# A change to a kernel

A Trainium2 kernel in raw Bass. Each change is traced through the code before it is run; then its result is given, and at the end why.

## The inputs

From the reference program:

~~~python
D_MODEL = 1024
BATCH = 1
SEQ = 128
DEPTH = 2
DEC_BATCH = 1
DEC_SEQ = 256
PAST_LEN = 128
GRID_W = 64
NA_HEADS = 8
NA_HEAD_DIM = 64
NA_WIDTH = NA_HEADS * NA_HEAD_DIM
WIN_R = 8
WIN_C = 16
NA_QB = WIN_C
NA_KBW = 2 * WIN_C
CTX_QBLOCK = 128
NEG_INF = -1e30
RET_HEADS = 4
RET_DK = 64
RET_DV = 128
RET_QK_WIDTH = RET_HEADS * RET_DK
RET_V_WIDTH = RET_HEADS * RET_DV
RET_CHUNK = 64
RET_GN_EPS = 1e-5
ROPE_BASE = 10000.0
RWKV_HEADS = 8
RWKV_N = 64
RWKV_WIDTH = RWKV_HEADS * RWKV_N
RWKV_LORA_W = 64
RWKV_LORA_A = 64
RWKV_LORA_G = 128
RWKV_DECAY_SCALE = 0.606531
RWKV_GN_EPS = 64e-5
RWKV_SIZES = (RWKV_WIDTH, RWKV_WIDTH, RWKV_WIDTH, RWKV_LORA_W, RWKV_LORA_W, RWKV_LORA_A, RWKV_LORA_A, RWKV_LORA_G)
RWKV_SHIFT_WIDTH = 3 * RWKV_WIDTH + 2 * RWKV_LORA_W + 2 * RWKV_LORA_A + RWKV_LORA_G
N_BRANCH = 3
BRANCH_WIDTH = 512
P_IN = 3 * NA_WIDTH + 2 * RET_QK_WIDTH + 2 * RET_V_WIDTH + RWKV_SHIFT_WIDTH + N_BRANCH * D_MODEL
PEER_HEADS = 8
PEER_NKEYS = 128
~~~

The reference program's inputs, by name, type and shape:

~~~text
x_prompt: float32 [1, 128, 1024]
x_sample: float32 [1, 256, 1024]
cache_na_k: float32 [1, 2, 8, 128, 64]
cache_na_v: float32 [1, 2, 8, 128, 64]
state_ret: float32 [1, 2, 2, 4, 64, 128]
state_rwkv: float32 [1, 2, 2, 8, 64, 64]
c: float32 [1, 1024]
c_ctx: float32 [1024]
w_mod: float32 [2, 1024, 6144]
b_mod: float32 [2, 6144]
w_in: float32 [2, 1024, 8064]
na_rpb: float32 [2, 8, 15, 31]
ret_decay_logit: float32 [2, 2, 4]
ret_gn_w: float32 [2, 512]
ret_gn_b: float32 [2, 512]
rwkv_mu: float32 [2, 1920]
rwkv_w0: float32 [2, 2, 512]
rwkv_w_up: float32 [2, 2, 64, 512]
rwkv_a0: float32 [2, 2, 512]
rwkv_a_up: float32 [2, 2, 64, 512]
rwkv_g_up: float32 [2, 128, 512]
rwkv_k_k: float32 [2, 512]
rwkv_k_a: float32 [2, 512]
rwkv_r_k: float32 [2, 8, 64]
rwkv_gn_w: float32 [2, 512]
rwkv_gn_b: float32 [2, 512]
w_br: float32 [2, 3, 512, 1024]
w_out: float32 [2, 1024, 1024]
ln_a_g: float32 [2, 1024]
ln_a_b: float32 [2, 1024]
ln_f_g: float32 [2, 1024]
ln_f_b: float32 [2, 1024]
peer_wq: float32 [2, 1024, 1024]
peer_keys: float32 [2, 8, 2, 128, 64]
peer_u: float32 [2, 16384, 1024]
peer_v: float32 [2, 16384, 1024]
~~~

## The kernel

This version passes the check below. Parts that the changes do not touch are left out, as marked.

~~~python
from contextlib import ExitStack
import numpy as np
import concourse.bass as bass
from concourse import mybir
ALU = mybir.AluOpType
ACT = mybir.ActivationFunctionType
F32 = mybir.dt.float32
U32 = mybir.dt.uint32
BF16 = mybir.dt.bfloat16
X_AXIS = mybir.AxisListType.X
P = 128
D = 1024
KT = D // P
DEPTH = 2
NT = 3
T = NT * P
# ... lines 17 to 19 left out
HN = 8
# ... lines 21 to 33 left out
Q_NA, K_NA, V_NA, Q_RT, K_RT, V_RT, G_RT, R_RW, K_RW, V_RW, W_RW, A_RW, GL_RW = (
    0, 4, 8, 12, 14, 16, 20, 24, 28, 32, 36, 37, 38)
NZ = 39
# ... lines 37 to 45 left out
def shape_constants():
    p = np.arange(P)
    parts = {}
    parts["ident"] = np.eye(P)
# ... lines 50 to 80 left out
    parts["before"] = np.concatenate([s < t, s > t], 1)
# ... lines 82 to 101 left out
def per_mix(tag):
    nt = TILES[tag]
    p, s = int(tag == "p"), int(tag == "s")
    steps = 2 * nt
    n = {"normed": 2 * nt, "norm_T": 4 * nt, "h_ready": 4 * nt, "proj": NZ, "z_act": (NZ + 1) // 2, "z_dve": NZ // 2,
         "bias_in": 16 * 33 * s, "bias_turned": 2 * s, "bias_ready": 2 * s, "na_in": 32 * s, "na_T": 2 * p + 3 * s,
         "na_tok": 2 * p + 3 * s, "na_out": 4, "stored": 112 * p, "decay_in": 144 * p, "ret_in": 64 * s, "ret_swap": s,
         "ret_T": 2, "ret_tok": 2, "ret_kleft": p, "ret_qdec": s, "ret_head": 6 * s, "ret_o": nt, "ret_S": 2 * p,
         "ret_states": 2 * p, "ret_normed": nt, "ret_oT": nt, "ret_exp": 2, "ret_affine": nt,
         "rw_tanh_root": 2, "rw_shift": 15, "rw_in": 48, "rw_state_in": 64 * s, "rw_state": steps + s, "rw_out": p,
         "rw_vtok": 1 if p else 2}
    for name in ("na_scores", "na_biased", "na_max", "na_exp", "na_prob", "na_turned", "na_PT", "na_values"):
        n[name] = HN * nt
    for name in ("ret_rope", "ret_scores", "ret_att", "ret_ln", "ret_lg", "ret_sig", "ret_done", "rw_norm", "rw_ready", "rw_gl", "rw_turn", "rw_O", "rw_OT", "rw_bonus", "rw_gate", "rw_affine",
                 "rw_done"):
        n[name] = 1
    for name in ("rw_sq", "rw_sums", "rw_sig", "rw_lora", "rw_L", "rw_exp", "rw_prep", "keys_turned", "keys_act"):
        n[name] = 2
    for name, each in (("rw_pairs", 3), ("rw_masked", 2), ("rw_tok", 2), ("rw_M", 12), ("rw_T", 12), ("rw_XY", 12),
                       ("rw_Tc", 10), ("rw_XYp", 10), ("rw_rhs", 1), ("rw_rhsc", 1), ("rw_alpha", 2), ("rw_alphac", 2),
                       ("rw_o", 1), ("rw_S", 1)):
        n[name] = each * steps
    for name in ("gate_spread", "gate_set"):
# ... lines 125 to 132 stand in the diff
    rows = P * nt
    n.update({"chosen": units, "final_tops": units, "final_exp": units, "u_used": rows, "v_used": rows, "strip": rows // 4 * s,
              "row_gelu": rows // GROUP, "row_w": rows // GROUP, "no_T": 4 * nt * s, "w_T": 4 * nt * s,
              "peer_res": 2 * nt, "lnf_in": 32, "x_done": nt})
    return n
GROUP = 16
UNITS = {"p": [(0, 0, 2), (0, 2, 2), (0, 4, 4)], "s": [(0, 0, 2), (0, 2, 2), (0, 4, 4), (1, 0, 4), (1, 4, 4)]}
UNIT_AT = {k: [P * t + TOPK * h0 for t, h0, _ in v] for k, v in UNITS.items()}
UNIT_BY = {("p", 0): [0, 12, 30], ("s", 0): [0, 16, 40, 70, 100], ("p", 1): [0, 12, 30], ("s", 1): [0, 30, 62, 122, 182]}
LEAD = {"p": 9, "s": 0}
ROWBUF = {("p", 0): 6, ("s", 0): 8, ("p", 1): 6, ("s", 1): 16}
# ... lines 144 to 149 stand in the diff
              "gate": (26, 26, 24), "branch": (26, 26, 12), "out": (26, 26, 8), "query": (26, 26, 16)},
        "s": {"norm": (-9, -9, 1), "proj": (-9, 50, 39), "ret": (50, 56, 2), "prep": (56, 59, 3), "scan": (59, 84, 24),
              "gate": (84, 114, 24), "branch": (114, 124, 12), "out": (124, 130, 8), "query": (130, 158, 16)},
        "p": {"norm": (0, 8, 1), "proj": (8, 130, 39), "ret": (130, 146, 2), "prep": (146, 160, 3), "scan": (160, 206, 12),
              "gate": (206, 251, 24), "branch": (251, 273, 12), "out": (273, 288, 8), "query": (288, 318, 16)}}
def build(nc, a, out):
    y_prompt, y_sample, new_na_k, new_na_v, new_state_ret, new_state_rwkv = out
    ctx = ExitStack()
    with ctx:
        def sb(name, shape, dt=F32):
            return ctx.enter_context(nc.sbuf_tensor(name, shape, dt))
        sems = {}
        def sem(name):
            if name not in sems:
                sems[name] = ctx.enter_context(nc.semaphore(name))
            return sems[name]
        const = sb("const", [P, WHERE["reverse"].start])
        X = sb("X", [P, NT, D])
        hT = sb("hT", [P, KT, T])
        gate = sb("gate", [P, 2, NSEQ, D])
        lnp = sb("lnp", [P, 2, D])
# ... lines 171 to 179 left out
        pair = [ctx.enter_context(nc.psum_tensor(f"pair{i}", [P, D], F32)) for i in range(3)]
        ps = [v[:, 512 * c:512 * (c + 1)] for v in pair for c in range(2)]
# ... lines 182 to 188 left out
        def before(tag, l, name):
            return l * (COUNT["p"][name] + COUNT["s"][name]) + (COUNT["p"][name] if tag == "s" else 0)
        ident = K("ident")
        block = ctx.enter_context(nc.Block())
        chain = {"dve": 0, "act": 0}
        def linker(eng, key):
            def link(ins):
                chain[key] += 1
                ins.then_inc(sem(key + "_chain"), 1)
                eng.wait_ge(sem(key + "_chain"), chain[key])
            return link
        turns = {"square_ready": 0, "root_ready": 0, "row_square": 0, "row_root": 0}
        def rsqrt(dve, link, ins, v, eps, op, asked="square_ready", given="root_ready"):
# ... lines 202 to 224 left out
        for tag_, l_ in MIXES[1:]:
# ... lines 226 to 250 left out
        def chunk_here(eng, kind, l, c):
            n = CHUNK_NO[kind, l, c]
            eng.wait_ge(sem(f"chunk_in{SLOT[n]}"), 16 * (TURN[n] + 1))
            _, k, w = chunk_source(kind, l, c)
            return slot(n, k, w)
        def chunk_released(eng, n):
            kind, l, c = SEQ[n]
            if kind == "mod":
                eng.wait_ge(sem("mod_mm"), 12 * l + c + 1)
            elif c < 10:
                eng.wait_ge(sem("proj"), before(kind, l, "proj") + min(4 * c + 4, NZ))
            elif c < 16:
                eng.wait_ge(sem("gate_mm"), before(kind, l, "gate_mm") + 4 * (c - 10) + 4)
            elif c < 19:
                eng.wait_ge(sem("branch_mm"), before(kind, l, "branch_mm") + 8 * (c - 16) + 8)
            elif c < 21:
                eng.wait_ge(sem("out_mm"), before(kind, l, "out_mm") + 2 * TILES[kind] + c - 20)
            else:
                eng.wait_ge(sem("query_mm"), before(kind, l, "query_mm") + 4 * (c - 21) + 4)
# ... lines 270 to 289 left out
        def pe_cond(pe):
            pe.wait_ge(sem("const_in"), 16)
            pe.wait_ge(sem("c_in"), 32)
            nc.tensor.transpose(ps[0][:, 0:16], crow[0:16, :], ident[0:16, 0:16]).then_inc(sem("cond"), 1)
# ... lines 294 to 305 left out
        def pe_par(pe, l):
            pe.wait_ge(sem(f"param_in{l}"), 176)
            nc.tensor.transpose(ps[4 + l][:, 0:NPAR + 48], prow[0:NPAR + 48, l, :], ident[0:NPAR + 48, 0:NPAR + 48])\
# ... lines 309 to 315 left out
        def pe_mod(pe):
            def head(g):
                l, c = divmod(g, 12)
# ... lines 319 to 350 left out
        def act_mod(act):
            for g in range(N_MOD):
# ... lines 353 to 355 left out
                nc.scalar.activation(mrow[:, g % 2, :], mod_bank(g), ACT.Copy).then_inc(sem("mod_row"), 1)
# ... lines 357 to 360 left out
        def dve_mod(dve):
            def out(g):
                l, c = divmod(g, 12)
# ... lines 364 to 387 left out
        def mix(tag, l, pump):
            nt = TILES[tag]
            t0 = FIRST[tag]
            sample = tag == "s"
            seq = t0
            T = P * nt
            STEP = 2 * nt
            NCH = 2 * nt
            tokens = slice(P * t0, P * t0 + T)
            nth = 2 * l + t0
            par = pars[:, l, :]
            def consts_here(eng):
                if nth == 0:
                    eng.wait_ge(sem("const_rest"), 16)
            def at(name, n):
                return before(tag, l, name) + n
            def mix_before(eng):
                if nth:
                    eng.wait_ge(sem("hrow"), at("hrow", 0))
            ZT = arena[:, 0:NZ * T].rearrange("p (z t) -> p z t", t=T)
            oT = arena[:, NZ * T:(NZ + 12) * T].rearrange("p (b z t) -> p b z t", b=3, t=T)
            TMP = (NZ + 12) * T
# ... lines 410 to 417 stand in the diff
            def dve_norm(dve, link):
                if l == 0:
                    dve.wait_ge(sem("x_in_" + tag), 16)
                mix_before(dve)
                for t in range(nt):
                    dve_norm_tile(dve, link, 0, t)
                pump("dve", "norm", 0)
            def pe_norm(pe, k):
                if k == 0:
                    mix_before(pe)
                for t in range(nt):
                    pe.wait_ge(sem("normed"), at("normed", nt * k + t + 1))
                    for hh in range(2):
                        q = 2 * t + hh
# ... lines 432 to 438 stand in the diff
                if k == 0:
                    mix_before(act)
                else:
                    act.wait_ge(sem("gate_mm"), at("gate_mm", 24))
                def evict(t):
                    for hh in range(2):
                        q = 2 * t + hh
                        act.wait_ge(sem("norm_T"), at("norm_T", 2 * nt * k + q + 1))
                        for i in range(4):
# ... lines 448 to 454 stand in the diff
                for t in range(nt):
                    if k:
                        pump("act", "out", 2 + 4 * t)
                    act_root(act, stat[:, 13:14])
                    if k:
                        act_root(act, stat[:, 13:14])
                    if t:
                        evict(t - 1)
                if k == 0:
                    pump("act", "norm", 0)
                    if nth == 0:
                        act.wait_ge(sem("mod_out"), 4)
                evict(nt - 1)
            def z_bank(z):
                return ps[4 + z % 2][:, 0:T]
            def z_out_wait(eng, z):
                eng.wait_ge(sem("z_dve" if z % 2 else "z_act"), at("z_dve" if z % 2 else "z_act", z // 2 + 1))
            def pe_proj(pe):
                pump("pe", "norm", 0)
                consts_here(pe)
                pe.wait_ge(sem("h_ready"), at("h_ready", 2 * nt))
                for z in range(NZ):
                    pump("pe", "proj", z)
                    c, j = divmod(z, 4)
# ... lines 479 to 486 left out
                    for k in range(KT):
                        ins = nc.tensor.matmul(z_bank(z), w[:, k, P * j:P * (j + 1)], hT[:, k, tokens],
# ... lines 489 to 492 left out
                    elif z >= NA_TILES:
                        pe_na_step(pe, z - NA_TILES)
            def act_proj(act):
                consts_here(act)
                for z in range(NZ):
                    pump("act", "proj", z)
                    if z % 2 == 0:
                        act.wait_ge(sem("proj"), at("proj", z + 1))
                        nc.scalar.activation(ZT[:, z, :], z_bank(z), ACT.Copy).then_inc(sem("z_act"), 1)
                    if z == NA_TILES - 1:
                        act_na_start(act)
                    elif z >= NA_TILES:
                        act_na_step(act, z - NA_TILES)
            def dve_proj(dve, link):
                consts_here(dve)
                for z in range(NZ):
                    pump("dve", "proj", z)
                    if z % 2:
                        dve.wait_ge(sem("proj"), at("proj", z + 1))
                        nc.vector.tensor_copy(ZT[:, z, :], z_bank(z)).then_inc(sem("z_dve"), 1)
# ... lines 513 to 521 left out
            NB = TMP
            if sample:
# ... lines 524 to 528 left out
                NV = NB + 5632
                ktok0 = None
            else:
                NV = NB + 512
                ktok0 = area(NB, 512)
                bias = ckin = cvin = ckT = reverse = None
            vtok = area(NV, 512 * nt, r="p (t f) -> p t f", t=nt)
            SW = 384 if sample else P
            Sx = [area(NV + 512 * nt + b * SW, SW) for b in range(2)]
            PT = [area(NV + 512 * nt + (2 + b) * SW, SW).rearrange("p (j q) -> p j q", q=P) for b in range(2)]
            NU = HN * nt
            NJ = SW // P
# ... lines 541 to 557 left out
            def z_ready(eng, tiles=NZ):
                eng.wait_ge(sem("z_act"), at("z_act", (tiles + 1) // 2))
                eng.wait_ge(sem("z_dve"), at("z_dve", tiles // 2))
# ... lines 561 to 574 left out
                            pool.dma_start(bias[64 * r:64 * r + 64, 2 * h + tq, :].rearrange("p (a b) -> p a b", a=4),
                                           bass.AP(rpb.tensor, src, [[1, 64], [31, 4], [1, 64]])).then_inc(sem("bias_in"), 16)
            def pool_na_out(pool):
                if sample:
                    return
                pool.wait_ge(sem("na_tok"), at("na_tok", 2))
                pool.dma_start(new_na_k[0, l].rearrange("h t d -> t h d"),
                               ktok0.rearrange("p (h d) -> p h d", h=HN)).then_inc(sem("stored"), 16)
                pool.dma_start(new_na_v[0, l].rearrange("h t d -> t h d"),
                               vtok[:, 0, :].rearrange("p (h d) -> p h d", h=HN)).then_inc(sem("stored"), 16)
            def pe_na_start(pe):
                z_ready(pe, NA_TILES)
                if sample:
                    pe.wait_ge(sem("bias_ready"), at("bias_ready", 2))
                    pe.wait_ge(sem("na_in"), at("na_in", 32))
                    for z in range(4):
                        ins = nc.tensor.transpose(ps[3][:, P * z:P * (z + 1)], ckin[:, P * z:P * (z + 1)], ident)
                    ins.then_inc(sem("na_T"), 1)
                for t in range(nt):
                    for z in range(4):
                        ins = nc.tensor.transpose(ps[1 + t][:, P * z:P * (z + 1)], ZT[:, V_NA + z, P * t:P * (t + 1)], ident)
# ... lines 596 to 613 stand in the diff
                if n == 0:
                    pe.wait_ge(sem("na_tok"), at("na_tok", 3 if sample else 2))
                if n < NU:
                    h, t = divmod(n, nt)
                    rows = slice(64 * (h % 2), 64 * (h % 2) + 64)
                    if n:
                        pe.wait_ge(sem("na_biased"), at("na_biased", n))
                    bank = ps[0]
                    q = ZT[rows, Q_NA + h // 2, P * t:P * (t + 1)]
                    ins = nc.tensor.matmul(bank[:, 0:T], q, ZT[rows, K_NA + h // 2, 0:T], start=True, stop=True)
# ... lines 624 to 638 stand in the diff
                    pe.wait_ge(sem("na_PT"), at("na_PT", m + 1))
                    if m % (2 * nt) == 0 and m:
                        pe.wait_ge(sem("na_out"), at("na_out", m // (2 * nt)))
                    dst = na_values_bank(h // 2)[64 * (h % 2):64 * (h % 2) + 64, P * t:P * (t + 1)]
                    cols = slice(64 * h, 64 * h + 64)
                    if sample:
                        for j, v in enumerate((vtok[:, 0, cols], vtok[:, 1, cols], cvin[:, cols])):
                            ins = nc.tensor.matmul(dst, v, PT[m % 2][:, j, :], start=(j == 0), stop=(j == 2))
# ... lines 647 to 652 stand in the diff
                if n < NU:
                    act.wait_ge(sem("na_max"), at("na_max", n + 1))
# ... lines 655 to 667 stand in the diff
                    act.wait_ge(sem("na_values"), at("na_values", 2 * nt * (z + 1)))
                    nc.scalar.activation(oT[:, 0, z, :], na_values_bank(z), ACT.Copy).then_inc(sem("na_out"), 1)
            def dve_na_step(dve, link, n):
                if n == 0 and sample:
                    dve.wait_ge(sem("bias_ready"), at("bias_ready", 2))
                if n < NU:
                    h, t = divmod(n, nt)
                    dve.wait_ge(sem("na_scores"), at("na_scores", n + 1))
                    if n >= 2:
                        dve.wait_ge(sem("na_turned"), at("na_turned", n - 1))
                    bank = ps[0]
                    s = Sx[n % 2]
                    if sample:
                        nc.vector.scalar_tensor_tensor(s[:, 0:256], bank[:, 0:256], DH ** -0.5, bias[:, 2 * h + t, :],
                                                       ALU.mult, ALU.add)
                        nc.vector.tensor_scalar(s[:, 256:384], bank[:, 256:384], DH ** -0.5, None, ALU.mult)\
                            .then_inc(sem("na_biased"), 1)
                    else:
                        nc.vector.tensor_scalar(s, bank[:, 0:P], DH ** -0.5, None, ALU.mult).then_inc(sem("na_biased"), 1)
                    dve.wait_ge(sem("na_biased"), at("na_biased", n + 1))
                    nc.vector.tensor_reduce(small[:, n:n + 1], s, X_AXIS, ALU.max, negate=True).then_inc(sem("na_max"), 1)
                m = n - 1
                if 0 <= m < NU:
                    dve.wait_ge(sem("na_exp"), at("na_exp", m + 1))
                    link(nc.vector.reciprocal(small[:, 48 + m:49 + m], small[:, 24 + m:25 + m]))
                    s = Sx[m % 2]
                    nc.vector.tensor_scalar(s, s, small[:, 48 + m:49 + m], None, ALU.mult).then_inc(sem("na_prob"), 1)
# ... lines 695 to 727 left out
                    return
                lg = a["ret_decay_logit"]
                pool.dma_start(nlg, bass.AP(lg.tensor, l * 8, [[0, P], [1, 8]])).then_inc(sem("decay_in"), 16)
                for q in range(2):
                    for d in range(2):
                        for z in range(2):
                            pool.dma_start(ncol[64 * q:64 * q + 64, 2 * d + z:2 * d + z + 1],
                                           bass.AP(lg.tensor, l * 8 + 4 * d + 2 * z + q, [[0, 64], [1, 1]]))\
                                .then_inc(sem("decay_in"), 16)
            def pool_ret_out(pool):
                if sample:
                    return
                pool.wait_ge(sem("ret_states"), at("ret_states", 2))
                pool.dma_start(new_state_ret[0, l].rearrange("d h k v -> k (d h) v"),
                               r_sout[0:64, :].rearrange("p (g v) -> p g v", g=8)).then_inc(sem("stored"), 16)
            def pe_ret(pe):
                pump("pe", "ret", 0)
                z_ready(pe)
                pe.wait_ge(sem("na_out"), at("na_out", 4))
                if sample:
# ... lines 748 to 753 stand in the diff
                    ins.then_inc(sem("ret_T"), 1)
                pe.wait_ge(sem("ret_rope"), at("ret_rope", 1))
                if not sample:
                    for z in range(2):
                        ins = nc.tensor.transpose(ps[3][:, P * z:P * (z + 1)], ZT[:, K_RT + z, 0:P], ident)
                    ins.then_inc(sem("ret_T"), 1)
                pe.wait_ge(sem("ret_tok"), at("ret_tok", 2))
                for h in range(RH):
                    rows = slice(64 * (h % 2), 64 * (h % 2) + 64)
                    q, k = ZT[rows, Q_RT + h // 2, :], ZT[rows, K_RT + h // 2, :]
                    if sample:
                        for j in range(2):
                            ins = nc.tensor.matmul(ps[h][:, 256 * j:256 * (j + 1)], k[:, P * j:P * (j + 1)], q,
                                                   start=True, stop=True)
                    else:
                        ins = nc.tensor.matmul(ps[4 * (h % 2)][:, P * (h // 2):P * (h // 2) + P], k, q, start=True, stop=True)
                ins.then_inc(sem("ret_scores"), 1)
                pump("pe", "ret", 1)
                pe.wait_ge(sem("ret_att"), at("ret_att", 1))
                if sample:
# ... lines 774 to 804 left out
                for t in range(nt):
                    pe.wait_ge(sem("ret_normed"), at("ret_normed", t + 1))
                    for h in range(RH):
                        ins = nc.tensor.transpose(ps[0 if t == 0 else 2][:, P * h:P * (h + 1)], r_on[:, t, P * h:P * (h + 1)],
                                                  ident)
                    ins.then_inc(sem("ret_oT"), 1)
            def act_ret(act, link):
# ... lines 812 to 816 left out
                for t in range(nt):
                    act.wait_ge(sem("ret_T"), at("ret_T", t + 1))
                    nc.scalar.activation(r_vtok[:, t, :], ps[2 + t][:, :], ACT.Copy).then_inc(sem("ret_tok"), 1)
                if not sample:
                    act.wait_ge(sem("ret_T"), at("ret_T", 2))
                    nc.scalar.activation(r_ktok, ps[3][:, 0:256], ACT.Copy).then_inc(sem("ret_tok"), 1)
# ... lines 823 to 844 left out
                nc.scalar.activation(r_sig, ZT[:, G_RT:G_RT + 4, :].rearrange("p z t -> p (z t)"), ACT.Sigmoid)\
# ... lines 846 to 849 left out
                if not sample:
                    for d in range(2):
                        act.wait_ge(sem("ret_S"), at("ret_S", d + 1))
                        nc.scalar.activation(r_sout[0:64, 512 * d:512 * (d + 1)], ps[2 + d][0:64, :], ACT.Copy)\
# ... lines 854 to 862 left out
            def dve_ret(dve, link):
# ... lines 864 to 866 left out
                kk = ZT[:, K_RT:K_RT + 2, :]
                if sample:
                    qk = ZT[:, Q_RT:Q_RT + 4, :]
# ... lines 870 to 888 left out
                if sample:
                    link(nc.vector.tensor_copy(last, r_mask[:, :, 0, :]))
                    q = ZT[:, Q_RT:Q_RT + 2, :]
# ... lines 892 to 915 left out
                g = ZT[:, G_RT:G_RT + 4, :].rearrange("p z t -> p (z t)")
# ... lines 917 to 945 left out
            r_, k_, v_ = ZT[:, R_RW:R_RW + 4, :], ZT[:, K_RW:K_RW + 4, :], ZT[:, V_RW:V_RW + 4, :]
# ... lines 947 to 951 left out
            def unit(i):
                if i >= 12:
                    col = TMP + 5 * ZW + 512 * (i - 12)
                elif i < FIT:
# ... lines 956 to 982 left out
            def dve_shift(dve, link, z):
                z_out_wait(dve, z)
                v = ZT[:, z, :]
# ... lines 986 to 1027 left out
            def pe_rwkv(pe):
# ... lines 1029 to 1035 left out
                for d in range(2):
# ... lines 1037 to 1040 left out
                    for z in range(4):
                        nc.tensor.matmul(half(2, z, T), a_up[rows, P * z:P * (z + 1)], ZT[rows, A_RW, :],
# ... lines 1043 to 1046 left out
                    for z in range(4):
                        ins = nc.tensor.matmul(half(0, z, T), w_up[rows, P * z:P * (z + 1)], ZT[rows, W_RW, :],
# ... lines 1049 to 1076 left out
                for z in range(4):
                    ins = nc.tensor.matmul(half(2, z, T), g_up[:, P * z:P * (z + 1)], ZT[:, GL_RW, :], start=True, stop=True)
# ... lines 1079 to 1151 left out
            def act_rwkv(act, link):
                pump("act", "prep", 0)
                act.wait_ge(sem("rw_shift"), at("rw_shift", 15))
                nc.scalar.activation(ZT[:, W_RW, :], ZT[:, W_RW, :], ACT.Tanh).then_inc(sem("rw_tanh_root"), 1)
# ... lines 1156 to 1174 left out
                nc.scalar.activation(ZT[:, GL_RW, :], ZT[:, GL_RW, :], ACT.Sigmoid).then_inc(sem("rw_gl"), 1)
                turned = 0
                for s in range(NS):
                    pump("act", "scan", LEVELS * s)
                    act.wait_ge(sem("rw_pairs"), at("rw_pairs", 3 * s + 1))
                    for d in range(2):
                        ins = nc.scalar.activation(u_A[:, 256 * d:256 * (d + 1)].rearrange("p (z t) -> p z t", z=4),
                                                   ps[d][:, :].rearrange("p (z x t) -> p z x t", z=4, x=2)[:, :, 0, :], ACT.Copy)
                    ins.then_inc(sem("rw_tok"), 1)
                    act.wait_ge(sem("rw_pairs"), at("rw_pairs", 3 * s + 3))
                    nc.scalar.activation(u_K, ps[4][:, :], ACT.Copy)
                    ins = nc.scalar.activation(u_B, ps[5][:, :], ACT.Copy)
                    V, swapped = V_AT[s]
                    if not swapped:
                        turned += 1
                        act.wait_ge(sem("rw_vtok"), at("rw_vtok", turned))
                        ins = nc.scalar.activation(V, ps[2][:, :], ACT.Copy)
                    ins.then_inc(sem("rw_tok"), 1)
                    for j in range(1, LEVELS):
                        pump("act", "scan", LEVELS * s + j)
                        for d in range(2):
                            g = slice(256 * d, 256 * (d + 1))
                            act.wait_ge(sem("rw_T"), at("rw_T", level(s, j, d)))
                            nc.scalar.activation(u_T[:, g], ps[(5, 3)[d]][:, g], ACT.Copy).then_inc(sem("rw_Tc"), 1)
                    act.wait_ge(sem("rw_M"), at("rw_M", level(s, LEVELS - 1, 1)))
                    act.wait_ge(sem("rw_rhs"), at("rw_rhs", s + 1))
                    nc.scalar.activation(u_A, ps[2][:, :], ACT.Copy).then_inc(sem("rw_rhsc"), 1)
                    for d in range(2):
                        g = slice(256 * d, 256 * (d + 1))
                        act.wait_ge(sem("rw_alpha"), at("rw_alpha", 2 * s + d + 1))
                        nc.scalar.activation(u_M[:, g], ps[(5, 3)[d]][:, g], ACT.Copy, scale=-1.0).then_inc(sem("rw_alphac"), 1)
                if not sample:
                    act.wait_ge(sem("rw_turn"), at("rw_turn", 1))
                    nc.scalar.activation(u_out, ps[5][:, :], ACT.Copy).then_inc(sem("rw_out"), 1)
# ... lines 1209 to 1292 left out
            def dve_rwkv_step(dve, link, s, chunks):
# ... lines 1294 to 1299 left out
                for d in range(2):
                    nc.vector.tensor_tensor(part(u_G, d), scores(2 + d, 0), both("before", d), ALU.mult)
# ... lines 1302 to 1355 left out
            def spread_gate(pe, i):
                w, c = divmod(i, 2)
                if i >= 2:
                    pe.wait_ge(sem("gate_set"), at("gate_set", i - 1))
                for j in range(4):
                    z = (40 if w else 16) + 4 * c + j
                    ins = nc.tensor.matmul(ps[4 + i % 2][:, P * j:P * (j + 1)], modT[:, l, z, seq:seq + 1].to_broadcast([P, P]),
                                           ident, start=True, stop=True)
                ins.then_inc(sem("gate_spread"), 1)
            def set_gate(act, i):
                w, c = divmod(i, 2)
                act.wait_ge(sem("gate_spread"), at("gate_spread", i + 1))
                nc.scalar.activation(gate[:, w, seq, 512 * c:512 * (c + 1)], ps[4 + i % 2], ACT.Copy)\
                    .then_inc(sem("gate_set"), 1)
            def pe_merge(pe):
                for z in range(24):
# ... lines 1372 to 1381 left out
                    for k in range(KT):
                        ins = nc.tensor.matmul(ps[z % 2][:, 0:T], w[:, k, P * (z % 4):P * (z % 4) + P], hT[:, k, tokens],
# ... lines 1384 to 1388 left out
                for n in range(24):
                    pump("pe", "branch", n // 2)
                    b, z = divmod(n, 8)
# ... lines 1392 to 1402 left out
                for n in range(2 * nt):
                    pump("pe", "out", 2 * n)
                    t, c = divmod(n, 2)
# ... lines 1406 to 1412 left out
                    ins.then_inc(sem("out_mm"), 1)
            def act_merge(act):
                if l:
                    act.wait_ge(sem("x_done"), before(tag, l - 1, "x_done") + nt)
# ... lines 1417 to 1426 left out
            def dve_merge(dve, link):
                for n in range(24):
                    pump("dve", "branch", n // 2)
                    b, z = divmod(n, 8)
# ... lines 1431 to 1443 left out
                for n in range(2 * nt):
                    pump("dve", "out", 2 * n)
                    t, c = divmod(n, 2)
                    dve.wait_ge(sem("out_mm"), at("out_mm", n + 1))
# ... lines 1448 to 1473 left out
            def pe_select(pe):
                pe.wait_ge(sem("h_ready"), at("h_ready", 4 * nt))
                pe.wait_ge(sem("keys_in"), at("keys_in", 16))
                for h in range(PH):
                    ins = nc.tensor.transpose(ps[2 + h // 4][:, P * (h % 4):P * (h % 4) + P], keys_in[:, h, :], ident)
                    if h % 4 == 3:
                        ins.then_inc(sem("keys_turned"), 1)
                def query(h):
# ... lines 1482 to 1485 left out
                    for k in range(KT):
                        ins = nc.tensor.matmul(ps[4 + h % 2][:, 0:T], w[:, k, P * (h % 4):P * (h % 4) + P], hT[:, k, tokens],
                                               start=(k == 0), stop=(k == KT - 1))
                    ins.then_inc(sem("query_mm"), 1)
                def scores(h):
                    pe.wait_ge(sem("query_act"), at("query_act", h + 1))
                    if h == 0:
                        pe.wait_ge(sem("keys_act"), at("keys_act", 2))
                    if h >= 2:
                        pe.wait_ge(sem("score_act"), at("score_act", 2 * (h - 1)))
                    for s in range(2):
                        rows = slice(64 * s, 64 * s + 64)
                        for t in range(nt):
                            ins = nc.tensor.matmul(ps[2 * (h % 2) + s][:, P * t:P * (t + 1)],
                                                   q_T[rows, h, P * t:P * (t + 1)], keys_T[rows, h, :],
                                                   start=True, stop=True)
                        ins.then_inc(sem("score_mm"), 1)
                for h in range(PH + 1):
                    if h < PH:
                        query(h)
# ... lines 1506 to 1520 stand in the diff
                        ins.then_inc(sem("row_T"), 1)
            def act_select(act):
                for i in range(2):
                    act.wait_ge(sem("keys_turned"), at("keys_turned", i + 1))
                    nc.scalar.activation(keys_T[:, 4 * i:4 * i + 4, :].rearrange("p h k -> p (h k)"), ps[2 + i][:, :],
                                         ACT.Copy).then_inc(sem("keys_act"), 1)
                for h in range(PH + 1):
                    if h < PH:
                        pump("act", "query", 2 * h)
                        act.wait_ge(sem("query_mm"), at("query_mm", h + 1))
                        nc.scalar.activation(q_T[:, h, :], ps[4 + h % 2][:, 0:T], ACT.Copy).then_inc(sem("query_act"), 1)
                    if h:
                        for s in range(2):
# ... lines 1534 to 1544 stand in the diff
                pool_rwkv_in(pool)
                pool_na(pool)
                pump("pool", "proj", NZ - 1)
                pool_na_out(pool)
                pool_ret(pool)
                pump("pool", "ret", 1)
                pool_ret_out(pool)
                pump("pool", "prep", 0)
                pool_rwkv_state(pool)
                pump("pool", "scan", LEVELS * NS - 1)
                pool_rwkv_out(pool)
                pool_ln_rows(pool)
                pump("pool", "out", 4 * nt - 2)
                pool_keys(pool)
            def pe_mix(pe):
                pe_norm(pe, 0)
                pe_proj(pe)
                pe_ret(pe)
                pe_rwkv(pe)
                pe_merge(pe)
                pe_norm(pe, 1)
# ... lines 1566 to 1587 left out
        u_rows = a["peer_u"].rearrange("l e d -> (l e) d")
        v_rows = a["peer_v"].rearrange("l e d -> (l e) d")
        row_acc = ps[6:8]
        def experts(tag, l):
            nt = TILES[tag]
            t0 = FIRST[tag]
            seq = t0
            NROW = P * nt
            NB = ROWBUF[tag, l]
            OWN = ROWBUF[tag, 0]
            units, unit_at, unit_by = UNITS[tag], UNIT_AT[tag], UNIT_BY[tag, l]
            NUNIT = len(units)
            base = BASE[tag]
            def at(name, n):
                return before(tag, l, name) + n
            row_no, row_noT = ([arena[:, base + P * (i * nt + t):base + P * (i * nt + t + 1)].bitcast(U32)
                                for t in range(nt)] for i in (0, 4))
            row_f, row_dot, row_g = ([arena[:, base + P * (i * nt + t):base + P * (i * nt + t + 1)]
                                      for t in range(nt)] for i in (1, 2, 3))
            row_wT = row_f
            STRIP = base + 5 * P * nt
# ... lines 1609 to 1619 stand in the diff
                return v.rearrange("p (k d) -> p k d", k=KT)
            ln_g = tile_cols(hT, 0)
            ln_b = split(gate[:, 0, 0, :]) if tag == "p" else tile_cols(hT, 1)
            if tag == "p":
                TOPS, CAND, EQ, TOP = 12032, 6400, 6944, 9216
            else:
                TOPS = BUF + OWN * D
                CAND, EQ, TOP = TOPS + 1024, TOPS + 1568, TOPS + 3616
                assert TOP + 768 <= 28416
            res_tmp = [(rowbuf[0] if tag == "p" else area(EQ, D))[:, 512 * c:512 * (c + 1)] for c in range(2)]
            row_max = row_small[:, 4:8]
            sc = SCORES[tag]
            top_v = arena[:, TOPS:TOPS + 256 * nt].rearrange("p (t s h k) -> p t s h k", t=nt, s=2, h=PH)
            top_i = arena[:, TOPS + 256 * nt:TOPS + 512 * nt].bitcast(U32).rearrange("p (t s h k) -> p t s h k", t=nt, s=2, h=PH)
            cand_all = arena[:, CAND:CAND + UH * NCAND].rearrange("p (h x) -> p h x", h=UH)
            eqs_all = [arena[:, EQ + 1024 * s:EQ + 1024 * (s + 1)] for s in range(2)]
            def tops(col, n, dt=F32):
                v = arena[:, TOP + col:TOP + col + n]
                return v if dt is F32 else v.bitcast(dt)
            tif_all = tops(0, 128).rearrange("p (s h k) -> p s h k", s=2, h=UH)
            fs_all = [tops(128 + 64 * b, 64).rearrange("p (h k) -> p h k", h=UH) for b in range(2)]
# ... lines 1641 to 1750 left out
            def strip_at(t, n):
                q, i = divmod(n, 8)
                return start_at(t, q) + 4 * i
            def token(m):
                q, n = divmod(m, 32)
# ... lines 1756 to 1763 left out
            def fetched_into(b):
                return sum(len(range(b, 2 * P * TILES[m[0]], ROWBUF[m])) for m in MIXES[:nth_of(tag, l)] if b < ROWBUF[m])
            def row_here(eng, which, t, k):
                i = FETCH_NO[which, t, k]
                eng.wait_ge(sem(f"row_in{i % NB}"), 16 * (fetched_into(i % NB) + i // NB + 1))
# ... lines 1769 to 1771 left out
            def row_used(eng, i):
                _, which, t, k = FETCH[i]
                if which:
                    eng.wait_ge(sem("v_used"), at("v_used", P * t + k + 1))
                else:
                    eng.wait_ge(sem("u_used"), at("u_used", P * t + k + 1))
            def pool_rows(pool):
# ... lines 1779 to 1781 left out
                for v in range(END):
                    while i < len(FETCH) and (i < NB or free_at(i - NB) <= v):
# ... lines 1784 to 1794 left out
                        elif i >= OWN:
# ... lines 1796 to 1800 left out
                    if v == NROW + 2:
                        pool.wait_ge(sem("u_used"), at("u_used", NROW))
# ... lines 1803 to 1806 left out
            def dve_rows(dve, link):
                def weigh(c):
                    t, k = divmod(GROUP * c, P)
# ... lines 1810 to 1831 left out
                for v in range(END):
# ... lines 1833 to 1845 left out
                    if v < NROW:
                        t, k = divmod(v, P)
                        if k == 0:
                            tile_rows_ready(dve, t)
                        row = split(row_here(dve, 0, t, k))
                        nc.vector.tensor_tensor_reduce(row, row, tile_rows(t), 1.0, 0.0, ALU.mult, ALU.add,
                                                       row_dot[t][:, k:k + 1]).then_inc(sem("u_used"), 1)
# ... lines 1853 to 1865 left out
                    for t in range(nt):
                        for n in range(0 if ON_DVE else 32):
                            if v == strip_at(t, n):
                                if 32 * t + n >= 2:
                                    dve.wait_ge(sem("v_used"), at("v_used", P * t + 4 * n - 4))
                                q, i = divmod(n, 8)
# ... lines 1872 to 1879 left out
                    if v == END - 1:
                        for t in range(nt):
# ... lines 1882 to 1885 left out
                            link(nc.vector.tensor_tensor(split(row), split(row), ln_g, ALU.mult))
                            nc.vector.tensor_tensor(split(row), split(row), ln_b, ALU.add).then_inc(sem("x_done"), 1)
                            dve.wait_ge(sem("x_done"), at("x_done", t + 1))
                    yield
            def act_rows(act):
                def quarter_turned(dst, src, q):
                    cols = slice(32 * q, 32 * q + 32)
                    for g in range(4):
                        for j in range(4):
                            ins = nc.scalar.activation(dst[32 * j:32 * j + 32, 32 * q + 8 * g:32 * q + 8 * g + 8],
                                                       src[32 * g:32 * g + 32, cols].rearrange("p (m j) -> p j m", j=4)[:, j, :],
                                                       ACT.Copy)
# ... lines 1898 to 1900 left out
                for v in range(END):
# ... lines 1902 to 1910 left out
                    if v >= GROUP + 2 and v % GROUP == 2 and v // GROUP - 1 < NROW // GROUP:
                        c = v // GROUP - 1
                        t, k = divmod(GROUP * c, P)
                        cols = slice(k, k + GROUP)
                        act.wait_ge(sem("u_used"), at("u_used", GROUP * (c + 1)))
# ... lines 1916 to 1925 left out
            def sum_half(c, m, row):
                n, g = divmod(m, 4)
# ... lines 1928 to 1949 left out
        def program(key, eng, mods, link=None):
            riding = {"rows": mods(eng), "at": 0, "end": MOD_STEPS, "tag": "m"}
# ... lines 1952 to 1959 left out
            args = (eng,) if link is None else (eng, link)
            for tag, l in MIXES:
                run = mix(tag, l, pump)[key]
                run(*(args if key in ("act", "dve") else (eng,)))
# ... lines 1964 to 1966 left out
                riding.update(rows=make(eng, link) if key == "dve" else make(eng), at=-LEAD[tag], end=rows["end"],
# ... lines 1968 to 2026 left out
~~~

## The check

Each version is built for the chip and then run in the instruction-level simulator with its race detector on. The run must end, and the outputs must be finite and agree with the reference within bounds. A version can fail by a data race, a semaphore race, a deadlock, NaN or inf, wrong values, a read of memory that it has not written, or a refusal by the build. The simulator fills memory that was never written with NaN and refuses most reads of bytes that still belong to an earlier tile. The race detector takes semaphore waits and drains, with what follows from them, as order. Queue order serves between TensorE's matmuls and transposes, except in the row-tile case below; on another engine it does not order a compute instruction's write after an earlier compute instruction's read, whatever the distance. It also counts as data races, when nothing orders them, two engines on one PSUM bank and 32-partition quadrant, reads included; two matmuls from different row tiles of one tiling mode into one bank and quadrant; and two Pool instructions in which different Q7 cores both read or both write the same 16 partitions, the cores being counted from each operand's start partition. A wait on an engine's compute instruction covers its earlier compute instructions. Most reads of SBUF or PSUM bytes last written under another tensor's name are refused, padding included.

## Change 1, to the kernel above

~~~diff
--- before.py
+++ after.py
@@ -125,8 +125,9 @@
         n[name] = 4
     for name in ("gate_mm", "gate_act", "branch_mm", "branch_dve"):
         n[name] = 24
-    for name in ("out_mm", "row_T", "hrow"):
+    for name in ("out_mm", "row_T"):
         n[name] = 2 * nt
+    n["hrow"] = 2
     n.update({"merged": 8, "ln_in": 32, "x_mid": nt, "keys_in": 16, "query_mm": 8, "query_act": 8, "score_mm": 16,
               "score_act": 16})
     units = len(UNITS[tag])
@@ -144,6 +145,8 @@
 COUNT = {"p": per_mix("p"), "s": per_mix("s")}
 MIXES = [("p", 0), ("s", 0), ("p", 1), ("s", 1)]
 ROWS_STAY = {m: m == ("s", 1) for m in MIXES}
+FIRST_STAYS = {m: m == ("s", 0) for m in MIXES}
+NARROW = {m: m == ("p", 1) for m in MIXES}
 N_MOD = 12 * DEPTH
 MOD_STEPS = N_MOD + 2
 RIDE = {"m": {"norm": (0, 5, 1), "proj": (5, 5, 39), "ret": (5, 11, 2), "prep": (11, 14, 3), "scan": (14, 26, 12),
@@ -410,8 +413,12 @@
             XN = TMP
             def xnorm(t):
                 return area(XN + D * t, D)
-            def norm_bank(q):
-                return ps[2 + q % 2]
+            narrow = NARROW[tag, l]
+            def norm_bank(k, q):
+                return ps[(0 if narrow and k == 0 else 2) + q % 2]
+            def first_rows_done(eng):
+                if narrow:
+                    eng.wait_ge(sem("u_used"), before("s", 0, "u_used") + P)
             def dve_norm_tile(dve, link, k, t):
                 dve_layer_norm(dve, link, xnorm(t), X[:, t0 + t, :]).then_inc(sem("normed"), 1)
                 dve.wait_ge(sem("normed"), at("normed", nt * k + t + 1))
@@ -432,7 +439,7 @@
                         if q >= 2:
                             pe.wait_ge(sem("h_ready"), at("h_ready", 2 * nt * k + q - 1))
                         for i in range(4):
-                            ins = nc.tensor.transpose(norm_bank(q)[:, P * i:P * (i + 1)],
+                            ins = nc.tensor.transpose(norm_bank(k, q)[:, P * i:P * (i + 1)],
                                                       xnorm(t)[:, P * (4 * hh + i):P * (4 * hh + i + 1)], ident)
                         ins.then_inc(sem("norm_T"), 1)
             def act_norm(act, k):
@@ -448,7 +455,7 @@
                             kk = 4 * hh + i
                             j = 24 * k
                             ins = nc.scalar.activation(hT[:, kk, P * (t0 + t):P * (t0 + t + 1)],
-                                                       norm_bank(q)[:, P * i:P * (i + 1)],
+                                                       norm_bank(k, q)[:, P * i:P * (i + 1)],
                                                        ACT.Identity, bias=modT[:, l, j + kk, seq:seq + 1],
                                                        scale=modT[:, l, j + 8 + kk, seq:seq + 1])
                         ins.then_inc(sem("h_ready"), 1)
@@ -596,18 +603,31 @@
                     ins.then_inc(sem("na_T"), 1)
                 if not sample:
                     for z in range(4):
-                        ins = nc.tensor.transpose(ps[3][:, P * z:P * (z + 1)], ZT[:, K_NA + z, 0:P], ident)
+                        ins = nc.tensor.transpose(ps[0 if narrow else 3][:, P * z:P * (z + 1)], ZT[:, K_NA + z, 0:P], ident)
                     ins.then_inc(sem("na_T"), 1)
             def act_na_start(act):
                 if sample:
                     todo = [(ckT.rearrange("p z t -> p (z t)"), 3), (vtok[:, 0, :], 1), (vtok[:, 1, :], 2)]
                 else:
-                    todo = [(vtok[:, 0, :], 1), (ktok0, 3)]
+                    todo = [(vtok[:, 0, :], 1), (ktok0, 0 if narrow else 3)]
                 for i, (dst, bank) in enumerate(todo):
                     act.wait_ge(sem("na_T"), at("na_T", i + 1))
                     nc.scalar.activation(dst, ps[bank][:, :], ACT.Copy).then_inc(sem("na_tok"), 1)
             def na_values_bank(z):
                 return ps[1][:, 0:T]
+            def na_turned_bank(m):
+                return ps[1][:, 256:256 + SW] if narrow else ps[2 + m % 2][:, 0:SW]
+            def pe_na_turn(pe, m):
+                if 0 <= m < NU:
+                    pe.wait_ge(sem("na_prob"), at("na_prob", m + 1))
+                    if narrow and m:
+                        pe.wait_ge(sem("na_PT"), at("na_PT", m))
+                    elif m >= 2:
+                        pe.wait_ge(sem("na_PT"), at("na_PT", m - 1))
+                    for j in range(NJ):
+                        ins = nc.tensor.transpose(na_turned_bank(m)[:, P * j:P * (j + 1)], Sx[m % 2][:, P * j:P * (j + 1)],
+                                                  ident)
+                    ins.then_inc(sem("na_turned"), 1)
             def pe_na_step(pe, n):
                 if n >= NU + 3:
                     return
@@ -624,15 +644,8 @@
                     if sample:
                         ins = nc.tensor.matmul(bank[:, 256:384], q, ckT[rows, h // 2, :], start=True, stop=True)
                     ins.then_inc(sem("na_scores"), 1)
-                m = n - 2
-                if 0 <= m < NU:
-                    pe.wait_ge(sem("na_prob"), at("na_prob", m + 1))
-                    if m >= 2:
-                        pe.wait_ge(sem("na_PT"), at("na_PT", m - 1))
-                    for j in range(NJ):
-                        ins = nc.tensor.transpose(ps[2 + m % 2][:, P * j:P * (j + 1)], Sx[m % 2][:, P * j:P * (j + 1)],
-                                                  ident)
-                    ins.then_inc(sem("na_turned"), 1)
+                if not narrow:
+                    pe_na_turn(pe, n - 2)
                 m = n - 3
                 if m >= 0:
                     h, t = divmod(m, nt)
@@ -647,6 +660,8 @@
                     else:
                         ins = nc.tensor.matmul(dst, vtok[:, 0, cols], PT[m % 2][:, 0, :], start=True, stop=True)
                     ins.then_inc(sem("na_values"), 1)
+                if narrow:
+                    pe_na_turn(pe, n - 2)
             def act_na_step(act, n):
                 if n > NU + 3:
                     return
@@ -655,13 +670,18 @@
                     s = Sx[n % 2]
                     nc.scalar.activation(s, s, ACT.Exp, bias=small[:, n:n + 1], accum_out=small[:, 24 + n:25 + n])\
                         .then_inc(sem("na_exp"), 1)
+                if narrow:
+                    act_na_out(act, n)
                 m = n - 2
                 if 0 <= m < NU:
                     act.wait_ge(sem("na_turned"), at("na_turned", m + 1))
                     if m >= 2:
                         act.wait_ge(sem("na_values"), at("na_values", m - 1))
-                    nc.scalar.activation(PT[m % 2].rearrange("p j q -> p (j q)"), ps[2 + m % 2][:, 0:SW],
+                    nc.scalar.activation(PT[m % 2].rearrange("p j q -> p (j q)"), na_turned_bank(m),
                                          ACT.Copy).then_inc(sem("na_PT"), 1)
+                if not narrow:
+                    act_na_out(act, n)
+            def act_na_out(act, n):
                 first = 2 * nt + 3
                 if n >= first and (n - first) % (2 * nt) == 0:
                     z = (n - first) // (2 * nt)
@@ -748,6 +768,7 @@
                     for i in range(4):
                         ins = nc.tensor.matmul(half(0, i, 256), K("swap"), ZT[:, Q_RT + i, :], start=True, stop=True)
                     ins.then_inc(sem("ret_swap"), 1)
+                first_rows_done(pe)
                 for t in range(nt):
                     for z in range(4):
                         ins = nc.tensor.transpose(ps[2 + t][:, P * z:P * (z + 1)], ZT[:, V_RT + z, P * t:P * (t + 1)], ident)
@@ -1506,15 +1527,12 @@
                     if h:
                         scores(h - 1)
                 pe.wait_ge(sem("score_act"), at("score_act", 16))
-                for t in range(nt):
+                for t in reversed(range(nt)) if FIRST_STAYS[tag, l] else range(nt):
                     for hh in range(2):
-                        n = 2 * t + hh
-                        if ROWS_STAY[tag, l]:
+                        if sample:
                             bank = ps[2 * (1 - t) + hh]
                         else:
                             bank = ps[2 + hh]
-                        if n >= 2 and not ROWS_STAY[tag, l]:
-                            pe.wait_ge(sem("hrow"), at("hrow", n - 1))
                         for i in range(4):
                             ins = nc.tensor.transpose(bank[:, P * i:P * (i + 1)],
                                                       hT[:, 4 * hh + i, P * (t0 + t):P * (t0 + t + 1)], ident)
@@ -1534,11 +1552,11 @@
                             act.wait_ge(sem("score_mm"), at("score_mm", 2 * (h - 1) + s + 1))
                             nc.scalar.activation(sc[:, h - 1, s, :, :].rearrange("p t k -> p (t k)"),
                                                  ps[2 * ((h - 1) % 2) + s][:, 0:T], ACT.Copy).then_inc(sem("score_act"), 1)
-                for n in range(0 if ROWS_STAY[tag, l] else 2 * nt):
-                    t, hh = divmod(n, 2)
-                    act.wait_ge(sem("row_T"), at("row_T", 2 * t + 2))
+                for hh in range(0 if ROWS_STAY[tag, l] else 2):
+                    t = nt - 1
+                    act.wait_ge(sem("row_T"), at("row_T", 2))
                     ins = nc.scalar.activation(hT[:, 4 * hh:4 * hh + 4, P * (t0 + t):P * (t0 + t + 1)],
-                                               ps[2 + hh][:, :].rearrange("p (k d) -> p k d", k=4), ACT.Copy)
+                                               ps[(0 if sample else 2) + hh][:, :].rearrange("p (k d) -> p k d", k=4), ACT.Copy)
                     ins.then_inc(sem("hrow"), 1)
             def pool_mix(pool):
                 pool_decays(pool)
@@ -1609,11 +1627,14 @@
             strip = [area(STRIP + P * b, P, r="p (g x) -> p g x", g=4) for b in range(2)]
             BUF = STRIP + 256
             rowbuf = [arena[:, BUF + D * b:BUF + D * (b + 1)] if b < OWN else area(D * (b - OWN), D) for b in range(NB)]
-            stays = ROWS_STAY[tag, l]
+            stays, first_stays = ROWS_STAY[tag, l], FIRST_STAYS[tag, l]
             def tile_rows(t):
-                return split(pair[1 - t][:, :]) if stays else tile_cols(hT, t)
+                return split(pair[1 - t][:, :]) if stays or (first_stays and t == 0) else tile_cols(hT, t)
             def tile_rows_ready(eng, t):
-                eng.wait_ge(sem("row_T" if stays else "hrow"), at("row_T" if stays else "hrow", 2 * t + 2))
+                if stays or (first_stays and t == 0):
+                    eng.wait_ge(sem("row_T"), at("row_T", 4 if first_stays else 2 * t + 2))
+                else:
+                    eng.wait_ge(sem("hrow"), at("hrow", 2))
             def tile_cols(v, t):
                 return v[:, :, P * (t0 + t):P * (t0 + t + 1)]
             def split(v):
~~~

### Trace

1. The diff in order, without judgement.
 - `per_mix`: `hrow` falls from 2·nt to 2 per mix; `row_T` stays 2·nt.
 - `FIRST_STAYS` is true for ("s", 0); `NARROW` is true for ("p", 1).
 - `norm_bank(k, q)`: narrow k=0 uses ps[0], ps[1] instead of ps[2], ps[3]; `first_rows_done` waits for s,0's `u_used` + 128.
 - NA start: narrow `ktok0` goes through ps[0].
 - NA turn: a new `pe_na_turn`; narrow turns go to ps[1][:, 256:384], and on PE the turn moves after the values matmul.
 - `act_na_step`: narrow runs `act_na_out` before the PT copy.
 - `pe_ret`: `first_rows_done(pe)` before the ps[2+t] transposes.
 - `pe_select`/`act_select`: s,0 transposes tile 1 first into ps[0], ps[1], tile 0 into ps[2], ps[3]; only tile nt-1 is copied to hT.
 - `experts`: `tile_rows` and `tile_rows_ready` follow.

2. Does the `hrow` count agree with its increments? The copy loop runs hh = 0, 1, so p,0, s,0 and p,1 each give 2; s,1 gives 0 and is last. `before("hrow")` is 0, 2, 4, 6 for the four mixes. `mix_before` in p,1 waits for 4, which p,0 and s,0 deliver. Counts agree.

3. Does s,0 read the right banks? With `reversed`, t=1 goes first: `ps[2 * (1 - t) + hh]` is ps[0], ps[1], bringing `row_T` to 2. Then t=0 goes to ps[2], ps[3], bringing it to 4. ACT waits for `row_T` 2 and copies from `ps[(0 if sample else 2) + hh]`, which is tile 1. The dots for t=0 wait for `row_T` 4 and read `pair[1]`, namely ps[2] and ps[3]. For p, nt=1: ps[2], ps[3], `row_T` 2. All these lines match. The removed `hrow` wait protected reuse of one bank pair by two tiles; here the tiles have separate pairs.

4. Can p,1's first norm overwrite ps[0], ps[1] while ACT still reads them? `pe_norm(k=0)` calls `mix_before(pe)`, a wait for `hrow` 4, incremented by the last of those two copies. The NA start uses ps[1] for V and ps[0] for K; the norm's last reads end in `h_ready`, and `pe_proj` waits for `h_ready` 2·nt. Closed by those waits.

5. Is tile 0 in ps[2], ps[3] safe until ret? In narrow form the printed NA users touch ps[0] and ps[1], and z banks are ps[4], ps[5]. `pe_ret` waits for `u_used` base + 128 before its first write to ps[2]. The dot for v=127 belongs to row visits issued within p,1's proj (8 to 130), so the DVE should have it queued by ret. `pump` itself is left out.

6. Does sharing ps[1] between values (columns 0:128) and turns (256:384) cause a bank conflict? The Trainium skill's PSUM page says any two engines on one bank and quadrant collide even at disjoint columns, so every ACT read of ps[1] must be ordered with PE writes.
 - PT copy m follows `na_turned` m+1. PE's next ps[1] write is values m, which waits for `na_PT` m+1. Closed.
 - `act_na_out` z runs at ACT step 5+2z, after ACT step 4+2z has waited for turn 2z+2. PE's next write is values 2z+2, which waits for `na_out` z+1. Closed, if these waits can all be met.

7. Can they be met? The new orders for narrow (nt=1, NU=8), with counts relative to `at`:
 - PE step n: scores n; then values n-3; then turn n-2 (`if narrow: pe_na_turn(pe, n - 2)` is last).
 - ACT step n: wait `na_max` n+1, exp n; then `act_na_out(act, n)`; then PT n-2.
 - DVE step n: wait `na_scores` n+1; for n ≥ 2, `dve.wait_ge(sem("na_turned"), at("na_turned", n - 1))`; scale, max n; then probability n-1.

8. First trips.
 - n=0, 1: scores, max and exp proceed; DVE step 1 gives probability 0.
 - n=2: PE issues scores 2, no values, turn 0 after `na_prob` 1. DVE step 2 needs `na_turned` 1, which is turn 0. ACT then does exp 2 and PT 0.
 - n=3: PE issues scores 3, values 0 (`na_PT` 1), turn 1 (`na_prob` 2, `na_PT` 1). DVE step 3 needs `na_turned` 2, which is turn 1. ACT: exp 3, PT 1.
 - n=4: scores 4, values 1 (`na_PT` 2; m=1 is odd, so no `na_out` wait), turn 2. DVE step 4 needs `na_turned` 3. ACT: exp 4, PT 2. All met.

9. Step n=5, taken per engine.
 - PE: scores 5, then values m=2. `na_PT` 3 is met by PT 2. Since `m % (2 * nt) == 0 and m` holds (2 % 2 = 0), PE executes `pe.wait_ge(sem("na_out"), at("na_out", 1))`. Turn 3 is queued behind this wait.
 - ACT: n=5 < 8, so it first executes `act.wait_ge(sem("na_max"), at("na_max", 6))`. Only afterwards does `act_na_out` run, where first = 5, z = 0, giving `na_out` 1.
 - DVE: `na_max` 6 comes from the reduce of step 5, behind `na_turned` 4. The fourth turn is m=3, which `pe_na_turn(pe, 5 - 2)` issues, after values 2.
 The circle is PE values 2 → `na_out` 1 → ACT exp 5 → `na_max` 6 → DVE step 5 → `na_turned` 4 → PE turn 3, which stands behind values 2.

10. Could something open the circle? `na_out` has base 4+4 = 8 at p,1, and p,0 and s,0 deliver exactly 8, so the ninth increment comes only from `act_na_out` with z=0. `na_turned` has base 8+16 = 24, likewise used up. A TensorE wait stands in that engine's program, and the partial reorder that the Trainium skill gives for TensorE only pulls LDWEIGHTS ahead; matmuls stay in program order, and a transpose is a matmul. In the old PE order turn 3 came before values 2, so DVE step 5 could advance; moving the turn removes that.

11. Weighing. The bank moves, the `hrow` counts and the ret guard hold on the printed lines. The NA order of narrow p,1 stops on every schedule at step 5, well before its ret phase. The forecast is a deadlock among PE, ACT and DVE in mix ("p", 1).

Verdict before the run: it deadlocks (chance of passing: 3 in 100).

### Result

The version deadlocked.

~~~text
DeadlockException: Deadlock detected!
simulate(): machine quiescent with 23 timeline(s) still parked — deadlock:
  core 0 I-12578: parked on SemWait { wait: SyncWait { sync_type: semaphore, id: 140, ant_name: Some("na_out"), wait_mode: sem_ge_imm, wait_value: Some(9), wait_reg: None }, receive_overhead_ns: 29 }
  core 0 I-1803: parked on SemWait { wait: SyncWait { sync_type: semaphore, id: 139, ant_name: Some("v_used"), wait_mode: sem_ge_imm, wait_value: Some(151), wait_reg: None }, receive_overhead_ns: 8 }
  core 0 I-20397: parked on SemWait { wait: SyncWait { sync_type: semaphore, id: 235, ant_name: Some("na_max"), wait_mode: sem_ge_imm, wait_value: Some(30), wait_reg: None }, receive_overhead_ns: 8 }
  core 0 I-205: parked on SemWait { wait: SyncWait { sync_type: semaphore, id: 108, ant_name: Some("proj"), wait_mode: sem_ge_imm, wait_value: Some(98), wait_reg: None }, receive_overhead_ns: 0 }
  core 0 I-25334: parked on SemWait { wait: SyncWait { sync_type: semaphore, id: 172, ant_name: Some("na_turned"), wait_mode: sem_ge_imm, wait_value: Some(28), wait_reg: None }, receive_overhead_ns: 7 }
[cut]
~~~

## Trying a fix

Step 9 of the trace found this circle. The message's `na_out` 9 is base 8 plus 1 (PE, values 2), `na_max` 30 is base 24 plus 6 (ACT, exp 5), and `na_turned` 28 is base 24 plus 4 (DVE step 5).

~~~diff
--- before.py
+++ after.py
@@ -666,4 +666,6 @@
                 if n > NU + 3:
                     return
+                if narrow:
+                    act_na_out(act, n)
                 if n < NU:
                     act.wait_ge(sem("na_max"), at("na_max", n + 1))
@@ -671,6 +673,4 @@
                     nc.scalar.activation(s, s, ACT.Exp, bias=small[:, n:n + 1], accum_out=small[:, 24 + n:25 + n])\
                         .then_inc(sem("na_exp"), 1)
-                if narrow:
-                    act_na_out(act, n)
                 m = n - 2
                 if 0 <= m < NU:
~~~

`act_na_out` at ACT step 5+2z now needs only values 2z+1, from PE step 4+2z, so values 2, turn 3 and `na_max` 6 can follow. ACT step 4+2z has already waited for turn 2z+2, and PE's next write to ps[1] waits for `na_out`, so the shared bank stays ordered. No count changes. The remaining risk is a second fault hidden by the stop: the ps[2] and ps[3] guard before ret, or left-out users of those banks. Chance of passing: 86 in 100.

The patched version passed the check.

The run confirms that the circle is gone and that no second fault shows in the simulator; it was not run on a chip. The patch cures the fault and gives up no overlap, since exp 5 already needed turn 3, behind PE's wait for `na_out`. The forecast's "ACT step 4+2z has already waited for turn 2z+2" fails at z=3: turns end at 7, and no values matmul follows.

## Why change 1 failed

By the code, an increment must not stand in its engine's queue behind a wait that needs work queued after the wait for that increment. Before the change, PE issued turn n-2 ahead of values n-3, so the late `act_na_out` was harmless. A chip would hang too: the Trainium skill's page on debugging hangs lists an unsatisfiable set of semaphore waits as a cause. Not run there.

The trace in hindsight. The forecast of a deadlock was right. Step 9 decided it, and steps 8 and 10, which also hold, supply the trips before it and the bases.

Step 5 rested on the left-out `pump` for the claim that the dot of v=127 is queued before ret. The failing run stops earlier and does not settle that. The patched version keeps the bank moves, the `hrow` count and `first_rows_done`, so that doubt is settled for the simulator. Step 6 holds the same slip as the forecast of the fix: at z=3 there is no turn 8 and no values matmul 8. Its conclusion stands, because turn 7 is the last and `pe_ret` waits for `na_out` 4 before it writes `ps[1]`.

To carry over. When a change reorders the per-step work of engines that wait for each other, walk every engine's queue through the steps where each wait fires, those of a wait such as `na_out` that comes only on some steps included, and check that its increment does not stand behind a wait which needs work queued after that wait.
